# A change to a kernel

A Trainium2 kernel in raw Bass. Each change is traced through the code before it is run; then its result is given, and at the end why.

## The inputs

From the reference program:

~~~python
D_MODEL = 2048
BATCH = 1
SEQ = 256
DEPTH = 2
N_MIXERS = 2
POOL_WINDOWS = (2, 4, 8, 16)
N_POOL_GROUPS = 4
POOL_GROUP_DIM = D_MODEL // N_POOL_GROUPS
ATTN_PATTERNS = ((128, 1), (512, 4), (2048, 16))
N_ATTN_GROUPS = 3
HEAD_DIM = 128
N_SLOTS = 8
GROUP_WIDTH = N_SLOTS * HEAD_DIM
QKV_WIDTH = 3 * N_ATTN_GROUPS * GROUP_WIDTH
BLOCK = 128
N_TOTAL_HEADS = N_ATTN_GROUPS * N_SLOTS
D_FF = 4 * D_MODEL
LN_EPS = 1e-5
DEEPNORM_ALPHA = (2 * DEPTH) ** 0.25
DEEPNORM_BETA = (8 * DEPTH) ** -0.25
N_POOL_LAYERS = (DEPTH + 1) // 2
N_ATTN_LAYERS = DEPTH // 2
DEPTH_2 = 1
MIX_WIDTH = D_MODEL
SSM_WIDTH = MIX_WIDTH // 2
SSM_GROUP = 16
SSM_GROUPS = SSM_WIDTH // SSM_GROUP
SSM_STATE = 64
DT_MIN = 1e-3
DT_MAX = 1e-1
QK_NOPE_DIM = 128
QK_ROPE_DIM = 64
V_HEAD_DIM = 128
MLA_WIDTH = MIX_WIDTH - SSM_WIDTH
MLA_HEADS = MLA_WIDTH // V_HEAD_DIM
Q_LORA_RANK = D_MODEL // 4
KV_LORA_RANK = D_MODEL // 8
ROPE_THETA = 10000.0
Q_BLOCK = 128
CONV_WIDTH = 3
RMS_EPS = 1e-6
def setup_inputs(seed=0):
    out = dict(first_inputs(seed))
    for name, value in second_inputs(seed + 1).items():
        if name != "x":
            out[name + "_2"] = value
    return out
def setup_inputs(seed=0):
    import zlib
    import numpy as np
    out = dict(_drawn_inputs(seed))
    spreads = {}
    factors = {'attn_norm_w_2': 3.322,
     'ssm_lambda_re_2': 200.0,
     'ssm_lambda_im_2': 32.088,
     'ssm_log_dt_2': 35.856,
     'ssm_b_re_2': 44.576,
     'ssm_b_im_2': 45.088,
     'ssm_c_re_2': 44.448,
     'ssm_c_im_2': 44.68,
     'ssm_b_glu_2': 3.357}
    for name, (base, spread) in spreads.items():
        noise = np.random.default_rng([zlib.crc32(name.encode()), seed]).standard_normal(out[name].shape)
        drawn = base * np.exp(spread * noise) if base else spread * noise
        out[name] = __import__('jax').numpy.asarray(drawn.astype(out[name].dtype))
    for name, factor in factors.items():
        out[name] = (out[name] * factor).astype(out[name].dtype)
    return out
~~~

## The kernel

This version passes the check below. Parts that the changes do not touch are left out, as marked.

~~~python
from contextlib import ExitStack
import concourse.bass as bass
from concourse import mybir
F32 = mybir.dt.float32
F32R = mybir.dt.float32r
I32 = mybir.dt.int32
ALU = mybir.AluOpType
ACT = mybir.ActivationFunctionType
AX = mybir.AxisListType
P = 128
T = 256
D = 2048
DT = D // P
# ... lines 14 to 18 left out
N_HEADS = 8
N_GROUPS = 3
HD = 128
ROPE = 64
# ... lines 23 to 26 left out
MLA_SCALE = (HD + ROPE) ** -0.5
POOL_WINDOWS = (2, 4, 8, 16)
PAD = 16
STEP = 4
ROUND = 8
# ... lines 32 to 37 stand in the diff
for _name, _n in STAGES:
    QUAD[_name] = N_QUADS
    N_QUADS += _n
BLOCK, _b = {}, 0
for _name, _n in (("pool_in", 4), ("pool_group", 4), ("mlp0", 16), ("mlp1", 16), ("proj", 4), ("ffn", 22)):
# ... lines 43 to 57 left out
            ("mla_q_norm_w_2", 4), ("mla_kv_norm_w_2", 2), ("ssm_out_norm_w_2", 8), ("mla_out_norm_w_2", 8),
            ("ffn_conv_w_2", 3 * 2 * FF2 // P), ("ffn_conv_b_2", 2 * FF2 // P))
FEAT, N_FEAT = {}, 0
# ... lines 61 to 68 stand in the diff
    N_CONST += _n
LO0, _l = {}, 0
for _name, _n in (("mix0", 4), ("mlp0", 4), ("mix1", 4), ("attn2", 4), ("q", 1), ("kv", 1), ("mla", 2), ("ffn2", 4)):
# ... lines 72 to 88 left out
MIXER = [("proj", i) for i in range(15)]
for _i in range(8):
    MIXER.append(("mla", _i))
    if 2 <= _i <= 5:
        MIXER.append(("glu", _i - 2))
    if _i >= 6:
# ... lines 95 to 101 stand in the diff
    def __init__(self, eng, sem):
        self.eng, self.sem, self.n, self.it, self.per = eng, sem, 0, None, 0
    def __call__(self, ins):
        ins.then_inc(self.sem, 1)
        self.n += 1
    def settle(self):
        if self.it is None:
            self.eng.wait_ge(self.sem, self.n)
        else:
            self.eng.wait_ge(self.sem, self.it * self.per + self.n)
# ... lines 112 to 117 left out
def build(nc, x_t, x_rows, gain_rows, weights, ssm_compact, ssm_skip, features, consts, dist_table, ssm_lam, positions, out):
    with ExitStack() as ctx:
        def sem(name):
            return ctx.enter_context(nc.semaphore(name))
        def sb(name, shape, dt=F32, scope=ctx):
            return scope.enter_context(nc.sbuf_tensor(name, shape, dt))
# ... lines 124 to 128 left out
        row_std = sb("row_std", [P, 2])
        row_rstd = sb("row_rstd", [P, 2])
        row_square = sb("row_square", [P, 2])
        ssm_std = sb("ssm_std", [P, 2])
        ssm_rstd = sb("ssm_rstd", [P, 2])
        std = sb("std", [P, T])
        rstd = sb("rstd", [P, T])
        lam = sb("lam", [P, 3, 32])
        par = sb("par", [P, 7, 32])
        pow_re = sb("pow_re", [P, 32, ROUND])
        pow_im = sb("pow_im", [P, 32, ROUND])
# ... lines 140 to 148 stand in the diff
        sb("to_line", [P, (-((nc.sbuf_base + 31) // 32 * 32) % 512) // 4])
        raw = sb("raw", [P, SLOTS, CW])
        whi = sb("whi", [P, SLOTS, CW], F32R)
        wlo = sb("wlo", [P, SLOTS, CW], F32R)
        resid = sb("resid", [P, 2, D])
        arena = (nc.sbuf_base + 31) // 32 * 32
        def at(name, kib, shape, dt=F32):
            return nc.alloc_sbuf_tensor_at(name, shape, dt, offset=arena + int(kib * 1024))
# ... lines 157 to 198 left out
        mix_in = at("mix_in", 58, [P, 7, T])
# ... lines 200 to 202 left out
        scan_tmp = scan_room[:, 0:588].rearrange("p (k n) -> p k n", k=2)
        rest_tmp = scan_room[:, 588:784].rearrange("p (k n) -> p k n", k=2)
        cq_hi = at("cq_hi", 0, [P, 4, T], F32R)
# ... lines 206 to 219 stand in the diff
        gelu_lo = at("gelu_lo", 81, [P, 8, T], F32R)
        gate_out = at("gate_out", 32, [P, 8, T])
        ssm_tmp = at("ssm_tmp", 40, [P, 8, T])
# ... lines 223 to 227 left out
        ps = ctx.enter_context(nc.psum_tensor("ps", [P, 8, 512], F32))
        drive_dram = nc.dram_tensor("drive_tables", (PAIRS, P, 2 * P), F32, kind="Internal").ap()
        read_dram = nc.dram_tensor("read_tables", (PAIRS, P, 3 * P), F32, kind="Internal").ap()
        def half(bank, h):
            return ps[:, bank, h * T:(h + 1) * T]
# ... lines 233 to 238 left out
        def m_buf(slot, a, b):
            return m_io[:, slot % 2, a:b, :].rearrange("p a t -> p (a t)")
        def fcol(name, i):
            return feat[:, bass.ds(FEAT[name] + i, 1)]
        def ccol(name, a=0, n=None, rows=P):
            n = dict(CONSTS)[name] - a if n is None else n
            return const[0:rows, CONST[name] + a:CONST[name] + a + n]
        landed = [sem(f"landed{i}") for i in range(SLOTS)]
        hi_ready, lo_ready, chunk_used = sem("hi_ready"), sem("lo_ready"), sem("chunk_used")
        x_landed = [sem(f"x_landed{i}") for i in range(4)]
        table_landed, lam_landed, out_landed = sem("table_landed"), sem("lam_landed"), sem("out_landed")
        ones_ready = sem("ones_ready")
        x_hi_ready, x_lo_ready, resid_landed, resid_ready = sem("x_hi_ready"), sem("x_lo_ready"), sem("resid_landed"), sem("resid_ready")
        tail_done, tok_var, tok_std, tok_xc, tok_turned, tok_y, x_scaled, row_used = (
            sem(n) for n in ("tail_done", "tok_var", "tok_std", "tok_xc", "tok_turned", "tok_y", "x_scaled", "row_used"))
        rows_landed = {n: sem("rows_landed_" + n) for n in ("mix0", "mlp0", "mix1", "mlp1", "final")}
        rows_biased, rows_squared, first_rstd = sem("rows_biased"), sem("rows_squared"), sem("first_rstd")
        block_free = sem("block_free")
        down_free = sem("down_free")
        tile_summed = sem("tile_summed")
        hidden_ready, hidden_hi, hidden_lo = sem("hidden_ready"), sem("hidden_hi"), sem("hidden_lo")
        conv_start, conv_done, sig_ready = sem("conv_start"), sem("conv_done"), sem("sig_ready")
        pad_ready, summed, pooled, pooled_hi, pooled_lo = (sem(n) for n in ("pad_ready", "summed", "pooled", "pooled_hi", "pooled_lo"))
        y_hi, y_lo, powers_ready = sem("y_hi"), sem("y_lo"), sem("powers_ready")
        norm_sq, norm_var, norm_std, norm_y, norm_hi, norm_lo = (
            sem(n) for n in ("norm_sq", "norm_var", "norm_std", "norm_y", "norm_hi", "norm_lo"))
        qk_summed, v_ready = sem("qk_summed"), sem("v_ready")
        scores_done, shift_ready, exp_done, prob_ready = sem("scores_done"), sem("shift_ready"), sem("exp_done"), sem("prob_ready")
        turned, turned_copied, head_done, head_hi, head_lo = (sem(n) for n in ("turned", "turned_copied", "head_done", "head_hi", "head_lo"))
        compact_landed, skip_landed, job_ready, job_turned, job_lags, job_copied, lags_copied, inner_ready, tables_stored, inner_stored = (
            sem(n) for n in ("compact_landed", "skip_landed", "job_ready", "job_turned", "job_lags", "job_copied", "lags_copied",
                             "inner_ready", "tables_stored", "inner_stored"))
        drive_landed = [sem(f"drive_landed{i}") for i in range(3)]
        read_landed, fill_free = sem("read_landed"), sem("fill_free")
        angles_ready, trig_ready, table_ready = sem("angles_ready"), sem("trig_ready"), sem("table_ready")
        drive_done, state_copied, scan_done, scan_rest_done, y_done, y_ready = (
            sem(n) for n in ("drive_done", "state_copied", "scan_done", "scan_rest_done", "y_done", "y_ready"))
# ... lines 276 to 283 stand in the diff
                  "mla": [(m_out_copied, 4 * p + 4) for p in range(2)]}
        def norm_tmp(name):
            return {"q": q_tmp, "kv": kv_tmp, "mla": mla_tmp}[name][:]
        def norm_ps(name):
            return half({"q": 0, "kv": 1, "mla": 4}[name], 0)
# ... lines 289 to 349 left out
        def copy_y(op, hf, n, rest):
            a, k = n // 4, n % 4
            banks, tiles = (slice(4, 6), slice(0, 4)) if hf == 0 else (slice(6, 7), slice(4, 6)) if rest else (slice(7, 8), slice(6, 8))
            src = ps[32 * k:32 * k + 32, banks, :].rearrange("p n (c a x) -> p (n c) a x", c=2, a=4)[:, :, a].rearrange(
                "p c (j b) -> p c j b", j=ROUND)
            dst = y_mix[32 * a:32 * a + 32, tiles, :].rearrange("p c (b j k) -> p c k j b", j=ROUND, k=STEP)[:, :, k]
            return op(dst, src, *rest)
        @block.sync
        def _(sp):
# ... lines 359 to 373 left out
            def load_row(name):
                sp.dma_start(row[name][:], gain_rows[ROWS[name]].partition_broadcast(P)).then_inc(rows_landed[name[:-2]], 16)
# ... lines 376 to 431 left out
        def _(act):
            step = Steps(act, act_steps)
            def hi1(q, s, width=CW):
                act.wait_ge(landed[s], q * 16 + 16)
                act.wait_ge(chunk_used, q * SLOTS + (s + 1))
                act.activation(whi[:, s, 0:width], raw[:, s, 0:width], ACT.Copy).then_inc(hi_ready, 1)
# ... lines 438 to 453 left out
            def norm_root(name):
# ... lines 455 to 457 left out
                act.activation(std[:], norm_ps(name), ACT.Sqrt, scale=1.0 / (NORMS[k][1] * P), bias=ccol("rms_eps")).then_inc(norm_std, 1)
            def norm_high(name, dst_hi):
# ... lines 460 to 463 left out
                for p in range(PIECES[k]):
                    act.wait_ge(norm_y, t0 + p + 1)
                    act.activation(dst_hi[:, p * w:p * w + w, :], y[:, p * w:p * w + w, :], ACT.Copy).then_inc(norm_hi, 1)
            def row_sqrt(name, tt, eps):
                act.wait_ge(tok_var, VARIANCE[name, tt] + 1)
                act.activation(row_std[:, tt:tt + 1], row_mv[:, tt, 1:2], ACT.Sqrt, bias=ccol(eps)).then_inc(tok_std, 1)
            def x_piece(name, y, p):
# ... lines 471 to 484 left out
                act.activation(xhi[:, 4 * p:4 * p + 4, :], y[:, p % 2], ACT.Copy).then_inc(norm_hi, 1)
# ... lines 486 to 504 left out
            def table_out(j, last=False):
# ... lines 506 to 508 left out
                act.activation(drive_out[:].rearrange("p e r c -> p (e r c)"), ps[:, 2, :], ACT.Copy).then_inc(job_copied, 1)
                act.wait_ge(job_lags, j + 1)
                for i in range(STEP):
                    rows = slice(32 * i, 32 * i + 32)
# ... lines 513 to 526 left out
            def mlp(name, tables=False):
# ... lines 528 to 534 left out
                def split(g, last=False):
# ... lines 536 to 538 left out
                    act.activation(last_hi[:] if last else hid_hi[:], hid[:], ACT.Copy).then_inc(hidden_hi, 1)
# ... lines 540 to 558 left out
                    hi1(q0 + 2 * n - 1, s)
                if tables:
                    inner_store(n - 2)
                    row_sqrt(name, 0, "ln_eps")
# ... lines 563 to 569 stand in the diff
            act.activation(par[:, 1, :], par[:, 1, :], ACT.Exp).then_inc(trig_ready, 1)
            for p in range(4):
                act.wait_ge(x_landed[p], 16)
                act.activation(xhi[:, 4 * p:4 * p + 4, :], x_in[:, 4 * p:4 * p + 4, :], ACT.Copy).then_inc(x_hi_ready, 1)
# ... lines 574 to 579 left out
            act.wait_ge(angles_ready, 3)
            act.activation(par[:, 2, :], par[:, 2, :], ACT.Sin)
            act.activation(par[:, 3, :], par[:, 3, :], ACT.Sin).then_inc(trig_ready, 1)
# ... lines 583 to 586 left out
            def copy_u(b):
                wait_used(act, b)
                act.activation(u_pad[:, bass.ds(b, 1), :, PAD:PAD + T].rearrange("p a n t -> p (a n) t"),
                               block_ps(b % 2), ACT.Copy).then_inc(block_free, 1)
            def pooled_high(g):
# ... lines 592 to 594 left out
                act.activation(pool_hi[:, g % 2], win_a[:, :, PAD:PAD + T] if (4 - g) % 2 else win_b[:, :, PAD:PAD + T],
                               ACT.Copy).then_inc(pooled_hi, 1)
            def mixed_high(g):
                grp = 3 - g
                act.wait_ge(block_free, 2 + BLOCK["pool_group"] + g + 1)
                act.activation(xhi[:, 4 * grp:4 * grp + 4, :], u_pad[:, g, :, PAD:PAD + T], ACT.Copy).then_inc(y_hi, 1)
# ... lines 601 to 605 left out
            pooled_high(0)
            hi1(2, 2)
            hi1(2, 3)
# ... lines 609 to 617 stand in the diff
            copy_u(2)
            g0 = QUAD["pool_group"]
            hi1(g0, 0)
# ... lines 621 to 636 left out
            def copy_v(h):
                wait_used(act, QUAD["attn"] + 3 * h)
                act.activation(v_rows[:, h % 2].rearrange("p g t d -> p t g d"), ps[:, 0:2, 0:V_ROW].rearrange("p t (g d) -> p t g d", d=HD),
                               ACT.Copy).then_inc(v_ready, 1)
            def copy_turned(h):
                act.wait_ge(turned, h + 1)
                act.activation(prob_t[:], ps[:, 4:7, 0:384], ACT.Copy).then_inc(turned_copied, 1)
            def copy_head(h):
                act.wait_ge(head_done, h + 1)
                act.activation(heads_hi[:, bass.ds(h, 1), :].rearrange("p a t -> p (a t)"), half(7, 0), ACT.Copy).then_inc(head_hi, 1)
# ... lines 647 to 682 left out
            def square_root(tt):
                act.wait_ge(rows_squared, tt + 1)
                act.activation(row_std[:, tt:tt + 1], row_square[:, tt:tt + 1], ACT.Sqrt, scale=1.0 / D, bias=ccol("rms_eps")).then_inc(tok_std, 1)
# ... lines 686 to 693 left out
            for nb in range(4):
                act.activation(row_block(xn, 0, nb), row_block(resid, 0, nb), ACT.Copy, scale=row_rstd[:, 0:1]).then_inc(tok_xc, 1)
# ... lines 696 to 707 left out
            def copy_u(b):
                wait_used(act, *PLACE["proj", 4 * b + 3])
                for a in range(4):
                    for k in range(STEP):
                        src = block_ps(b)[32 * a:32 * a + 32].rearrange("p c (b j k) -> p c k j b", j=ROUND, k=STEP)[:, :, k]
                        dst = u_step[32 * k:32 * k + 32, 16 * b + a:16 * b + 16:4, :].rearrange("p c (j b) -> p c j b", j=ROUND)
                        ins = act.activation(dst, src, ACT.Copy)
                ins.then_inc(block_free, 1)
            def copy_in(b):
                wait_used(act, *PLACE["proj", 4 * b + 3 if b < 3 else 14])
                n = 4 if b == 2 else 3
                act.activation(mix_in[:, 4 * b - 8:4 * b - 8 + n, :], block_ps(b % 2)[:, 0:n, :], ACT.Copy).then_inc(block_free, 1)
            def copy_state(i):
                act.wait_ge(drive_done, i + 1)
                act.activation(state[:, :, 4 * i:4 * i + 4, ROUND:], ps[:, 4 + i % 4, :].rearrange("p (e r c) -> p r e c", e=4, r=2),
                               ACT.Copy).then_inc(state_copied, 1)
# ... lines 724 to 742 left out
            wait_used(act, *PLACE["proj", 14])
            norm_squares_ahead("q", mix_in[:, 0:4, :])
            copy_in(3)
            norm_squares_ahead("kv", mix_in[:, 4:6, :])
# ... lines 747 to 749 left out
            norm_high("q", cq_hi)
            norm_root("kv")
            y_copies(0, 5, 8, False)
            norm_high("kv", ckv_hi)
# ... lines 754 to 760 stand in the diff
            def exps(h):
                act.wait_ge(m_shift, h + 1)
                act.activation(m_prob_buf[:, 0:128], m_prob_buf[:, 0:128], ACT.Exp, bias=m_max[:, 0:1], scale=MLA_SCALE,
                               accum_out=m_den[:, 0:1])
                act.activation(m_prob_buf[:, 128:384], m_prob_buf[:, 128:384], ACT.Exp, bias=m_max[:, 1:2], scale=MLA_SCALE,
                               accum_out=m_den[:, 1:2]).then_inc(m_exp, 1)
            def copy_turned_mla(h):
                act.wait_ge(m_turned, h + 1)
                act.activation(m_turned_buf[:, 0:384], ps[:, 3, 0:384], ACT.Copy).then_inc(m_pt, 1)
            def copy_out(h):
                act.wait_ge(m_out, h + 1)
                act.activation(mla_out[:, h, :], half(4, 0), ACT.Copy).then_inc(m_out_copied, 1)
# ... lines 773 to 776 left out
            def gelu_high(hf):
                act.wait_ge(gelu_ready, hf + 1)
                act.activation(gelu_hi[:, 4 * hf:4 * hf + 4, :], y_mix[:, 4 * hf:4 * hf + 4, :], ACT.Copy).then_inc(gelu_hi_ready, 1)
# ... lines 780 to 812 left out
            for h in range(1, N_HEADS):
# ... lines 814 to 822 left out
                if h == 6:
                    act.wait_ge(ssm_var, 1)
                    act.activation(ssm_std[:], ps[:, 5, 0:2], ACT.Sqrt, scale=1.0 / (8 * P), bias=ccol("rms_eps")).then_inc(ssm_root, 1)
# ... lines 826 to 836 left out
            def conv_first(g, half_):
# ... lines 838 to 840 left out
                for nt in range(4):
                    i = g * 4 + (half_ * (FF2 // P) + nt)
                    ins = act.activation(conv[:, 4 * half_ + nt, :], up_sum[:, half_, nt, :], ACT.Identity,
                                         scale=fcol("ffn_conv_w_2", i + 2 * (2 * FF2 // P)), bias=fcol("ffn_conv_b_2", i))
# ... lines 845 to 848 left out
            def ffn_split(g, last=False):
# ... lines 850 to 852 left out
                act.activation(end_hi[:] if last else hid_hi[:], hid[:], ACT.Copy).then_inc(hidden_hi, 1)
# ... lines 854 to 874 left out
        def _(dve):
# ... lines 876 to 907 left out
            def add_rows(nb, bank, sem_, n):
                r = rows_of(resid, nb)
                return dve.tensor_tensor(r, r, ps[:, bank:bank + 2, :], ALU.add).then_inc(sem_, n)
            def add_half(tt, nb, bank, sem_, value):
                r = row_block(resid, tt, nb)
                dve.tensor_tensor(r, r, ps[:, bank, :], ALU.add).then_inc(sem_, 1)
# ... lines 914 to 917 left out
            def add_block(nb, bank, sem_, n, value):
                add_rows(nb, bank, sem_, n)
# ... lines 920 to 949 left out
            def tail(name, last, sem_, base, y, q, widths=(CW,) * 4, norm_at=0, lo_at=0, n_early=1, none=False):
# ... lines 951 to 996 left out
            def sum_tile(out_, q, s, bank):
                wait_used(dve, q, s)
                dve.tensor_reduce(out_[:, s, :], ps[:, bank, :].rearrange("p (h t) -> p t h", h=2), axis=AX.X, op=ALU.add).then_inc(tile_summed, 1)
            def lo4_first(name, out_, q):
                banks = FIRST_BANKS[name]
                for s in range(SLOTS):
                    if s < 2:
                        wait_used(dve, q, s)
                        dve.tensor_copy(out_[:, s, :], half(banks[s], 0)).then_inc(tile_summed, 1)
# ... lines 1006 to 1033 left out
            dve.sem_inc(lo_ready, SLOTS)
            dve.memset(ones[:], 1.0).then_inc(ones_ready, 1)
            dve.memset(win_a[:, :, 0:PAD], 0.0)
            dve.memset(win_b[:, :, 0:PAD], 0.0)
            dve.memset(u_pad[:, :, :, 0:PAD].rearrange("p a n t -> p (a n) t"), 0.0).then_inc(pad_ready, 1)
# ... lines 1039 to 1061 stand in the diff
            dt = par[:, 0, :]
            op(par[:, 1, :], lr, dt, ALU.mult)
            dve.sem_inc(angles_ready, 1)
            op(par[:, 4, :], li, dt, ALU.mult)
            for p in range(4):
                a = slice(4 * p, 4 * p + 4)
# ... lines 1068 to 1076 stand in the diff
            n_re, den, a_im = (par[:, i, :] for i in (4, 5, 6))
            tmp = par[:, 0, :]
            op(a_re, par[:, 1, :], par[:, 3, :], ALU.mult)
            op(a_im, par[:, 1, :], par[:, 2, :], ALU.mult)
# ... lines 1081 to 1083 left out
            op(tmp, li, li, ALU.mult)
            op(den, den, tmp, ALU.add)
            op(z_re, n_re, lr, ALU.mult)
            op(tmp, a_im, li, ALU.mult)
            op(z_re, z_re, tmp, ALU.add)
            op(z_im, a_im, lr, ALU.mult)
            op(tmp, n_re, li, ALU.mult)
            op(z_im, z_im, tmp, ALU.subtract)
            step(dve.reciprocal(den, den))
            step.settle()
            op(z_re, z_re, den, ALU.mult)
            op(z_im, z_im, den, ALU.mult)
# ... lines 1096 to 1107 stand in the diff
            def factor_power(k):
                times(dve, step, tmp, z_pow[:, 0, k, :], z_pow[:, 1, k, :], z_pow[:, 0, k + 1, :], z_pow[:, 1, k + 1, :], a_re, a_im, na_im)
            def pooled_mean(g):
                dve.wait_ge(summed, g + 1)
                res = (win_a if (4 - g) % 2 else win_b)[:, :, PAD:PAD + T]
                dve.scalar_tensor_tensor(out=res, in0=res, scalar=1.0 / POOL_WINDOWS[3 - g], in1=u_pad[:, g, :, PAD:PAD + T],
                                         op0=ALU.mult, op1=ALU.subtract).then_inc(pooled, 1)
            def pooled_low(g):
                dve.wait_ge(pooled_hi, g + 1)
                res = win_a if (4 - g) % 2 else win_b
                dve.tensor_tensor(pool_lo[:, g % 2], res[:, :, PAD:PAD + T], pool_hi[:, g % 2].bitcast(F32),
# ... lines 1119 to 1127 left out
            def mixed_low(g):
                grp = 3 - g
                dve.wait_ge(y_hi, g + 1)
                dve.tensor_tensor(xlo[:, 4 * grp:4 * grp + 4, :], u_pad[:, g, :, PAD:PAD + T],
# ... lines 1132 to 1135 left out
            lo1(2, 0)
            rope_angles()
            lo1(2, 1)
# ... lines 1139 to 1149 stand in the diff
            step_power(2)
            step_power(3)
            lo1(3, 1)
# ... lines 1153 to 1164 left out
            dve.sem_inc(table_ready, 1)
# ... lines 1166 to 1212 left out
            def sum_qk(h, n):
                wait_used(dve, QUAD["attn"] + 3 * h + 1 + n // 4, n % 4)
                dve.tensor_reduce(qk_t[:, n // 2, n % 2, :], ps[:, QK_BANK[n], :].rearrange("p (h t) -> p t h", h=2), axis=AX.X,
                                  op=ALU.add).then_inc(qk_summed, 1)
# ... lines 1217 to 1262 left out
            def bias_rows_of(tt):
                open_rstd("mlp1", tt)
                dve.scalar_tensor_tensor(out=resid[:, tt, :], in0=resid[:, tt, :], scalar=row_rstd[:, tt:tt + 1], in1=row["mlp1_b"][:],
                                         op0=ALU.mult, op1=ALU.add).then_inc(rows_biased, 1)
# ... lines 1267 to 1295 left out
            def lo_mixer(i0, i1):
                for c in MIXER[i0:i1]:
                    lo1(*PLACE[c], MIXER_WIDTH[c[0]] if c[0] in MIXER_WIDTH else CW)
            def steps_of(hf, j0, j1):
                scan_steps(dve, step, scan_tmp, 16 * hf, SCAN_DVE, j0, j1)
            def close_scan(hf):
                for s0 in range(0, SCAN_DVE, 6):
# ... lines 1303 to 1317 stand in the diff
                step.settle()
                step(dve.tensor_reduce(m_max[:, 0:1], m_prob_buf[:, 0:128], AX.X, ALU.max))
                step(dve.tensor_reduce(m_max[:, 1:2], m_prob_buf[:, 128:384], AX.X, ALU.max))
                step.settle()
                dve.tensor_scalar(m_max[:], m_max[:], -MLA_SCALE, None, ALU.mult).then_inc(m_shift, 1)
            def softmax_out(h):
                dve.wait_ge(m_exp, h + 1)
# ... lines 1325 to 1327 left out
                dve.tensor_scalar(m_prob_buf[:, 128:384], m_prob_buf[:, 128:384], m_den[:, 1:2], None, ALU.mult).then_inc(m_prob, 1)
# ... lines 1329 to 1344 left out
            def gate_y(i):
                a = slice(2 * i, 2 * i + 2)
                dve.wait_ge(glu_sig, i + 1)
                dve.sem_inc(fill_free, 1)
# ... lines 1349 to 1385 left out
            lo_mixer(16, 17)
            scan_levels(dve, step, scan_tmp, 16, SCAN_DVE)
            close_scan(1)
# ... lines 1389 to 1404 stand in the diff
                gelu_out(hf)
            for hf in range(2):
# ... lines 1407 to 1415 stand in the diff
                lo_mixer(2 * h + 18, 2 * h + 20)
                if 2 <= h <= 5:
                    gated_low(h - 2)
# ... lines 1419 to 1423 left out
            norm("mla", "mla_out_norm_w_2", mla_out, mla_hi, mla_lo)
# ... lines 1425 to 1509 left out
        def _(pool):
# ... lines 1511 to 1513 left out
            for g in range(4):
# ... lines 1515 to 1517 left out
                src, shift = u_pad[:, g], 1
# ... lines 1519 to 1522 left out
                while shift < w:
                    dst = bufs[n % 2]
# ... lines 1525 to 1527 left out
                    src, shift, n = dst, shift * 2, n + 1
                assert (src is win_a) == ((4 - g) % 2 == 1)
                head = src[:, :, PAD:2 * PAD]
                pool.tensor_tensor(head, head, ccol("count", PAD * grp, PAD).unsqueeze(1).to_broadcast([P, 4, PAD]),
                                   ALU.mult).then_inc(summed, 1)
# ... lines 1533 to 1535 left out
            pool.sem_inc(inner_stored, 16)
            pool.sem_inc(tables_stored, 48)
            pool.sem_inc(job_copied, 1)
            pool.sem_inc(lags_copied, 1)
            pool.wait_ge(table_ready, 1)
            step.settle()
            with pool.Fori(0, JOBS) as j:
# ... lines 1543 to 1545 left out
                for e in range(2):
                    tile = bass.ds(j * 2 + e, 1)
                    def product(first, table, n, both, wide):
                        a, b = job_tmp[:, 0, :, 0:n, :], job_tmp[:, 1, :, 0:n, :]
                        src = compact[:, e, first:first + 2, :]
# ... lines 1551 to 1556 left out
                        for g in range(2):
                            rows = slice(64 * g, 64 * g + 64)
# ... lines 1559 to 1566 left out
                pool.sem_inc(job_ready, 1)
                pool.wait_ge(lags_copied, j + 2)
                pool.wait_ge(skip_landed, j * 16 + 16)
                pool.tensor_tensor(inner_out[:], inner_out[:], lag_out[:], ALU.add).then_inc(inner_ready, 1)
                step.leave(JOBS)
            tmp, c_last = par[:, 0, :], (c_pow[:, 0, STEP, :], c_pow[:, 2, STEP, :])
# ... lines 1573 to 1592 left out
            pool.sem_inc(powers_ready, 1)
            rest = 16 - SCAN_DVE
            for hf in range(2):
# ... lines 1596 to 1602 left out
                pool.sem_inc(scan_rest_done, 1)
# ... lines 1604 to 1608 left out
        def _(pe):
            pe.sem_inc(chunk_used, SLOTS)
            pe.sem_inc(block_free, 2)
            pe.sem_inc(down_free, 4)
            pe.sem_inc(head_lo, 1)
# ... lines 1614 to 1619 left out
            def tile(o, s, off, stride, kts, xh, xl, x_ready=None):
                for k in range(kts):
                    if x_ready is not None and k % 4 == 0:
                        pe.wait_ge(x_ready[0], x_ready[1] + k // 4 + 1)
                    c = slice(off + k * stride, off + k * stride + P)
                    ins = three(o, whi[:, s, c], wlo[:, s, c], xh[:, k, :], xl[:, k, :], k == 0, k == kts - 1)
                return ins
# ... lines 1627 to 1636 left out
            def wide_tile(q, s, bank, n_used):
# ... lines 1638 to 1640 left out
                wide_low(q, s, ps[:, bank, :], range(DT)).then_inc(chunk_used, n_used)
# ... lines 1642 to 1701 left out
            def turn_x(name, src, sem_, value, n_free):
# ... lines 1703 to 1709 left out
                            ins = pe.transpose(block_ps(TURNED_IN[name][nb])[:, i, tt * P:tt * P + P], src[:, tt, c], ccol("ident"))
# ... lines 1711 to 1827 left out
            def v_part(h, j):
# ... lines 1829 to 1835 left out
                def columns(k):
                    return slice((k - 4 * j) * V_ROW, (k - 4 * j + 1) * V_ROW)
# ... lines 1838 to 1946 left out
            def read_out(hf):
# ... lines 1948 to 1951 left out
                for e in range(16):
                    i = 16 * hf + e
                    o = ps[:, 4 + 2 * hf + e // 8, e % 8 * 64:e % 8 * 64 + 64]
                    pe.matmul(o, read_tab[:, e, 2, :], u_step[:, i, :], start=True, stop=False)
# ... lines 1956 to 1964 stand in the diff
                q, s = PLACE["proj", i]
                quad_tile(q, i // 4 % 2, i % 4, s, 1)
            block_first("attn2", QUAD["mixer"], n0 + 1)
# ... lines 1968 to 1976 left out
                proj_tile(i)
            read_out(0)
            for i in range(13, 15):
# ... lines 1980 to 2016 stand in the diff
                for b in range(3):
                    ins = pe.transpose(ps[:, 3, b * P:(b + 1) * P], m_prob_buf[:, b * P:(b + 1) * P], ccol("ident"))
                ins.then_inc(m_turned, 1)
            def mla_mix(h):
                pe.wait_ge(m_pt, h + 1)
                pt, v = m_turned_buf, m_buf(h, 3, 4)
                pe.matmul(ps[:, 4, 0:128], v[:, 0:HD], pt[:, 0:128], start=True, stop=True)
                pe.matmul(ps[:, 4, 128:256], v[:, 0:HD], pt[:, 128:256], start=True, stop=False)
                pe.matmul(ps[:, 4, 128:256], v[:, HD:2 * HD], pt[:, 256:384], start=False, stop=True).then_inc(m_out, 1)
# ... lines 2026 to 2042 left out
            def out_ready(kind, i):
# ... lines 2044 to 2049 left out
                elif i < 2:
                    pe.wait_ge(norm_lo, LO0["mla"] + i + 1)
# ... lines 2052 to 2062 left out
            def ssm_squares():
                pe.wait_ge(ssm_sq, 4)
                pe.wait_ge(rope_ready, N_HEADS + 1)
                for tt in range(2):
                    for k in range(8):
# ... lines 2068 to 2083 stand in the diff
                    mla_turn(h)
                    fill(h, 0)
                    mla_mix(h)
# ... lines 2087 to 2130 left out
def shape_constants():
    import numpy as np
    t = np.zeros((P, N_CONST), np.float32)
    def put(name, a):
        t[:a.shape[0], CONST[name]:CONST[name] + a.shape[1]] = a
    put("ident", np.eye(P))
    far = 1e37
    dist = np.zeros((P, 3 * 384), np.float32)
    lag = np.arange(T)[:, None] - np.arange(T)[None, :]
    for g, (window, dil) in enumerate(((128, 1), (512, 4), (2048, 16))):
        ok = (lag >= 0) & (lag <= window) & (lag % dil == 0)
        d = np.where(ok, lag, far)
        dist[:, 384 * g:384 * g + 128] = d[:P, :P]
        dist[:, 384 * g + 128:384 * g + 384] = d[P:, :]
    c = np.where(lag >= 0, 0.0, -far)
# ... lines 2146 to 2162 stand in the diff
def pack_weights(i):
    import numpy as np
    def columns(w, kts=DT):
        n = CW // kts
        return w.reshape(kts, P, -1, n).transpose(2, 1, 0, 3).reshape(-1, P, CW)
    def rows(w):
        return w.reshape(-1, 4, P, w.shape[1] // 512, 512).transpose(0, 3, 2, 1, 4).reshape(-1, P, CW)
    def mlp(up, down):
        u, d = columns(up).reshape(-1, 4, P, CW), rows(down).reshape(-1, 4, P, CW)
# ... lines 2172 to 2182 left out
    def blocks(w):
        return w.reshape(-1, 4, P, w.shape[1] // 512, 512).transpose(3, 0, 2, 1, 4).reshape(-1, P, CW)
    pool_out = i["pool_w_out"][0].reshape(4, 512, D)[::-1].reshape(D, D)
    parts = [columns(i["pool_w_in"][0]).reshape(4, 4, P, CW)[::-1].reshape(-1, P, CW),
             np.concatenate([rows(i["pool_w_group"][0, 3 - g]) for g in range(4)]),
             blocks(pool_out), mlp(i["mlp_w_up"][0], i["mlp_w_down"][0])]
    qkv = columns(i["attn_w_qkv"][0]).reshape(3, N_GROUPS, N_HEADS, P, CW).transpose(2, 1, 0, 3, 4)
    attn = np.zeros((N_HEADS, 3, 4, P, CW), np.float32)
    v = qkv[:, :, 2].reshape(N_HEADS, N_GROUPS, P, 4, 4, HD).transpose(0, 3, 2, 4, 1, 5)
    attn[:, 0, :, :, 0:4 * V_ROW] = v.reshape(N_HEADS, 4, P, 4 * V_ROW)
    attn[:, 1] = qkv[:, 0:2, 0:2].reshape(N_HEADS, 4, P, CW)
    attn[:, 2, 0:2] = qkv[:, 2, 0:2]
# ... lines 2195 to 2204 stand in the diff
    return np.concatenate(parts)
def pack_ssm(i):
    import numpy as np
    compact, skip = np.zeros((P, PAIRS, 4, 16), np.float32), np.zeros((PAIRS, STEP, 32, STEP, 32), np.float32)
    for n, part in enumerate(("re", "im")):
        b, c = i[f"ssm_b_{part}_2"][0].reshape(PAIRS, P, 16), i[f"ssm_c_{part}_2"][0].transpose(0, 2, 1).reshape(PAIRS, P, 16)
# ... lines 2211 to 2247 left out
~~~

## The check

Each version is built for the chip and then run in the instruction-level simulator with its race detector on. The run must end, and the outputs must be finite and agree with the reference within bounds. A version can fail by a data race, a semaphore race, a deadlock, NaN or inf, wrong values, a read of memory that it has not written, or a refusal by the build. The simulator fills memory that was never written with NaN and refuses most reads of bytes that still belong to an earlier tile.

## Change 1, to the kernel above

~~~diff
--- before.py
+++ after.py
@@ -32,6 +32,7 @@
 PAIRS = 32
 JOBS = 16
 SCAN_DVE = 12
+TWO_PI = 6.283185307179586
 STAGES = (("pool_in", 4), ("pool_group", 1), ("pool_out", 4), ("mlp0", 32), ("attn", 24), ("attn_out", 2),
           ("mlp1", 32), ("mixer", 11), ("ffn", 33))
 QUAD, N_QUADS = {}, 0
@@ -61,8 +62,8 @@
 for _name, _n in FEATURES:
     FEAT[_name] = N_FEAT
     N_FEAT += _n
-CONSTS = (("ident", P), ("causal", 384), ("slope", 24), ("sel", ROPE), ("rot", ROPE),
-          ("count", 4 * PAD), ("freq", 1), ("ln_eps", 1), ("rms_eps", 1))
+CONSTS = (("ident", P), ("causal", 384), ("slope", 24), ("twin", P),
+          ("count", 4 * PAD), ("freq", 1), ("turns", 1), ("quarter", 1), ("right", 1), ("sign", 1), ("ln_eps", 1), ("rms_eps", 1))
 CONST, N_CONST = {}, 0
 for _name, _n in CONSTS:
     CONST[_name] = N_CONST
@@ -95,7 +96,7 @@
         MIXER.append(("out_ssm", _i - 6))
 MIXER += [("out_ssm", i) for i in range(2, 8)] + [("out_mla", i) for i in range(8)] + [("none", 0)]
 PLACE = {c: (QUAD["mixer"] + i // SLOTS, i % SLOTS) for i, c in enumerate(MIXER)}
-MIXER_WIDTH = {"mla": 1280, "none": 16}
+MIXER_WIDTH = {"mla": 1536, "none": 16}
 FILL = {c: n for n, c in enumerate([("glu", i) for i in range(4)] + [("out_ssm", i) for i in range(4)]
                                   + [("out_mla", i) for i in range(4)])}
 class Steps:
@@ -140,9 +141,9 @@
         hop = sb("hop", [P, 4, 3, 32])
         c_pow = sb("c_pow", [P, 3, STEP + 1, 32])
         z_pow = sb("z_pow", [P, 3, STEP, 32])
-        rope_cos = sb("rope_cos", [ROPE, T])
-        rope_sin = sb("rope_sin", [ROPE, T])
-        pos_i = rope_cos[:].bitcast(I32)
+        rope_wave = sb("rope_wave", [P, T])
+        sb("spare", [P, T])
+        pos_i = rope_wave[:].bitcast(I32)
         row_max = sb("row_max", [P, 2])
         row_den = sb("row_den", [P, 2])
         m_max, m_den = row_max, row_den
@@ -206,14 +207,14 @@
         cq_lo = at("cq_lo", 4, [P, 4, T], F32R)
         ckv_hi = at("ckv_hi", 8, [P, 2, T], F32R)
         ckv_lo = at("ckv_lo", 10, [P, 2, T], F32R)
-        m_io = at("m_io", 12, [P, 2, 6, T])
+        m_io = at("m_io", 12, [P, 2, 4, T])
         q_tmp = at("q_tmp", 12, [P, 4, T])
         kv_tmp = at("kv_tmp", 18, [P, 2, T])
         y_mix = at("y_mix", 24, [P, 8, T])
         m_prob_buf = at("m_prob_buf", 58, [P, 384])
         m_turned_buf = at("m_turned_buf", 59.5, [P, 384])
-        k_rope = at("k_rope", 61, [ROPE, T])
-        rope_a = at("rope_a", 62, [ROPE, T])
+        k_rope = at("k_rope", 61, [P, T])
+        k_waved = at("k_waved", 62, [P, T])
         mla_out = at("mla_out", 50, [P, 8, T])
         gelu_tmp = at("gelu_tmp", 65, [P, 8, T])
         gelu_hi = at("gelu_hi", 73, [P, 8, T], F32R)
@@ -276,8 +277,8 @@
         ssm_sq, ssm_var, ssm_root, ssm_high, ssm_low, y_other = (sem(n) for n in ("ssm_sq", "ssm_var", "ssm_root", "ssm_high", "ssm_low", "y_other"))
         gelu_sq, gelu_arg, gelu_sig, gelu_ready, gelu_hi_ready, gelu_lo_ready, glu_sig, gated = (
             sem(n) for n in ("gelu_sq", "gelu_arg", "gelu_sig", "gelu_ready", "gelu_hi_ready", "gelu_lo_ready", "glu_sig", "gated"))
-        m_q, m_q_copied, m_kv_copied, rope_done, rope_ready, m_score, m_shift, m_exp, m_prob, m_turned, m_pt, m_out, m_out_copied = (
-            sem(n) for n in ("m_q", "m_q_copied", "m_kv_copied", "rope_done", "rope_ready", "m_score", "m_shift", "m_exp", "m_prob",
+        m_q, m_q_copied, m_kv_copied, k_wave_ready, rope_done, rope_ready, m_score, m_shift, m_exp, m_prob, m_turned, m_pt, m_out, m_out_copied = (
+            sem(n) for n in ("m_q", "m_q_copied", "m_kv_copied", "k_wave_ready", "rope_done", "rope_ready", "m_score", "m_shift", "m_exp", "m_prob",
                              "m_turned", "m_pt", "m_out", "m_out_copied"))
         act_steps, dve_steps, pool_steps = sem("act_steps"), sem("dve_steps"), sem("pool_steps")
         source = {"q": [(block_free, 2 + BLOCK["proj"] + 3)], "kv": [(block_free, 2 + BLOCK["proj"] + 4)],
@@ -563,7 +564,7 @@
                     table_out(n - 1, True)
                     inner_store(n - 1)
             act.dma_start(lam[:], ssm_lam).then_inc(lam_landed, 16)
-            act.dma_start(pos_i, positions.partition_broadcast(ROPE)).then_inc(lam_landed, 16)
+            act.dma_start(pos_i, positions.partition_broadcast(P)).then_inc(lam_landed, 16)
             act.wait_ge(lam_landed, 32)
             act.activation(par[:, 0, :], lam[:, 2, :], ACT.Exp).then_inc(trig_ready, 1)
             act.wait_ge(angles_ready, 1)
@@ -609,9 +610,8 @@
             copy_u(1)
             hi1(3, 0)
             hi1(3, 1)
-            act.wait_ge(angles_ready, 5)
-            act.activation(rope_sin[:], rope_sin[:], ACT.Sin)
-            act.activation(rope_cos[:], rope_cos[:], ACT.Sin).then_inc(trig_ready, 1)
+            act.wait_ge(angles_ready, 4)
+            act.activation(rope_wave[:], rope_wave[:], ACT.Sin, scale=ccol("sign")).then_inc(trig_ready, 1)
             pooled_high(1)
             hi1(3, 2)
             hi1(3, 3)
@@ -754,7 +754,7 @@
             y_copies(0, 8, 16, True)
             def copy_q(h):
                 act.wait_ge(m_q, h + 1)
-                act.activation(m_buf(h, 0, 2), ps[:, 0, :], ACT.Copy).then_inc(m_q_copied, 1)
+                act.activation(m_buf(h, 0, 1), half(0, 0), ACT.Copy).then_inc(m_q_copied, 1)
             def copy_kv(h):
                 wait_used(act, *PLACE["mla", h])
                 act.activation(m_buf(h, 2, 4), ps[:, 1, :], ACT.Copy).then_inc(m_kv_copied, 1)
@@ -1039,23 +1039,23 @@
             def op(out_, a, b_, o):
                 step(dve.tensor_tensor(out_, a, b_, o))
                 step.settle()
-            def reduce_angle(out_, angle, tmp, quarter):
+            def reduce_angle(out_, angle, tmp, turns, quarter, right):
                 def ts(o, a, s1, s2, o1, o2=ALU.bypass):
                     step(dve.tensor_scalar(o, a, s1, s2, o1, o2) if s2 is not None else dve.tensor_scalar(o, a, s1, None, o1))
                     step.settle()
-                two_pi = 6.283185307179586
+                two_pi = TWO_PI
                 c1 = 6.28125
                 c2 = 0.0019350051879882812
                 c3 = two_pi - c1 - c2
                 magic = 12582912.0
-                ts(tmp, angle, 1.0 / two_pi, 0.25 if quarter else 0.0, ALU.mult, ALU.add)
+                ts(tmp, angle, turns, quarter, ALU.mult, ALU.add)
                 ts(tmp, tmp, magic, None, ALU.add)
                 ts(tmp, tmp, magic, None, ALU.subtract)
                 for n, c in enumerate((c1, c2, c3)):
                     step(dve.scalar_tensor_tensor(out=out_, in0=tmp, scalar=-c, in1=angle if n == 0 else out_, op0=ALU.mult, op1=ALU.add))
                     step.settle()
-                ts(out_, out_, two_pi / 4 if quarter else 0.0, 3.1415925, ALU.add, ALU.min)
-                ts(out_, out_, -3.1415925, None, ALU.max)
+                ts(out_, out_, right, None, ALU.add)
+                ts(out_, out_, 3.1415925, -3.1415925, ALU.min, ALU.max)
             dve.wait_ge(lam_landed, 32)
             lr, li = lam[:, 0, :], lam[:, 1, :]
             dve.wait_ge(trig_ready, 1)
@@ -1068,9 +1068,9 @@
                 dve.wait_ge(x_hi_ready, p + 1)
                 dve.tensor_tensor(xlo[:, a, :], x_in[:, a, :], xhi[:, a, :].bitcast(F32), ALU.subtract).then_inc(x_lo_ready, 1)
             lo4(0)
-            reduce_angle(par[:, 2, :], par[:, 4, :], par[:, 5, :], False)
+            reduce_angle(par[:, 2, :], par[:, 4, :], par[:, 5, :], 1.0 / TWO_PI, 0.0, 0.0)
             dve.sem_inc(angles_ready, 1)
-            reduce_angle(par[:, 3, :], par[:, 4, :], par[:, 5, :], True)
+            reduce_angle(par[:, 3, :], par[:, 4, :], par[:, 5, :], 1.0 / TWO_PI, 0.25, TWO_PI / 4)
             dve.sem_inc(angles_ready, 1)
             dve.wait_ge(trig_ready, 3)
             a_re, na_im, z_re, nz_im, z_im = c_pow[:, 0, 1, :], c_pow[:, 2, 1, :], *(z_pow[:, i, STEP - 1, :] for i in range(3))
@@ -1096,12 +1096,12 @@
             step(dve.tensor_scalar(nz_im, z_im, -1.0, None, ALU.mult))
             step(dve.tensor_scalar(na_im, a_im, -1.0, None, ALU.mult))
             step.settle()
-            rope_tmp, rope_angle = std[0:ROPE, :], rstd[0:ROPE, :]
+            rope_tmp, rope_angle = std[:], rstd[:]
             def rope_angles():
                 step(dve.tensor_copy(rope_angle, pos_i))
                 step.settle()
                 dve.wait_ge(table_landed, 48)
-                step(dve.tensor_scalar(rope_angle, rope_angle, ccol("freq", rows=ROPE), None, ALU.mult))
+                step(dve.tensor_scalar(rope_angle, rope_angle, ccol("freq"), None, ALU.mult))
                 step.settle()
             def step_power(k):
                 times(dve, step, tmp, c_pow[:, 0, k, :], c_pow[:, 2, k, :], c_pow[:, 0, k - 1, :], c_pow[:, 2, k - 1, :], a_re, a_im, na_im)
@@ -1139,11 +1139,9 @@
             pooled_mean(0)
             lo1(2, 2)
             pooled_low(0)
-            reduce_angle(rope_sin[:], rope_angle, rope_tmp, False)
+            reduce_angle(rope_wave[:], rope_angle, rope_tmp, ccol("turns"), ccol("quarter"), ccol("right"))
             dve.sem_inc(angles_ready, 1)
             lo1(2, 3)
-            reduce_angle(rope_cos[:], rope_angle, rope_tmp, True)
-            dve.sem_inc(angles_ready, 1)
             lo1(3, 0)
             step(dve.memset(c_pow[:, 0, 0, :], 1.0))
             step(dve.memset(c_pow[:, 2, 0, :], 0.0))
@@ -1303,15 +1301,15 @@
                     scan_carry(dve, step, scan_tmp, 16 * hf + s0, 6)
                 scan_shift(dve, step, 16 * hf, SCAN_DVE)
                 dve.sem_inc(scan_done, 1)
-            def rope(n, dst):
-                dve.wait_ge(rope_done, n + 1)
-                bank = 5 if n else 3
-                step(dve.tensor_tensor(rope_a[:], ps[0:ROPE, bank, 0:T], rope_cos[:], ALU.mult))
-                step(dve.tensor_tensor(dst, ps[0:ROPE, bank, T:2 * T], rope_sin[:], ALU.mult))
-                step.settle()
-                dve.tensor_tensor(dst, dst, rope_a[:], ALU.add).then_inc(rope_ready, 1)
+            def wave_k():
+                dve.wait_ge(trig_ready, 4)
+                dve.tensor_tensor(k_waved[:], mix_in[:, 6, :], rope_wave[:], ALU.mult).then_inc(k_wave_ready, 1)
+            def rope_k():
+                dve.wait_ge(rope_done, 1)
+                dve.tensor_copy(k_rope[:], half(3, 0)).then_inc(rope_ready, 1)
             def rope_head(h):
-                rope(h + 1, m_buf(h, 4, 5)[0:ROPE, :])
+                dve.wait_ge(m_q, h + 1)
+                dve.tensor_tensor(m_buf(h, 1, 2), half(5, 0), rope_wave[:], ALU.mult).then_inc(rope_ready, 1)
             def softmax_in(h):
                 dve.wait_ge(m_score, h + 1)
                 step(dve.tensor_tensor(m_prob_buf[:, 0:384], ps[:, 2, 0:384], ccol("causal"), ALU.add))
@@ -1389,16 +1387,16 @@
             lo_mixer(17, 19)
             norm("q", "mla_q_norm_w_2", mix_in[:, 0:4, :], cq_hi, cq_lo)
             norm("kv", "mla_kv_norm_w_2", mix_in[:, 4:6, :], ckv_hi, ckv_lo)
-            dve.wait_ge(trig_ready, 4)
-            rope(0, k_rope[:])
+            wave_k()
+            rope_k()
             dve.wait_ge(y_done, 2)
             for n in range(16):
                 ins = copy_y(dve.tensor_copy, 1, n, ())
             ins.then_inc(y_other, 1)
             rope_head(0)
             gelu_in(0)
+            rope_head(1)
             softmax_in(0)
-            rope_head(1)
             softmax_out(0)
             gelu_in(1)
             for hf in range(2):
@@ -1407,9 +1405,9 @@
                 gelu_low(hf)
             lo_mixer(19, 20)
             for h in range(1, N_HEADS):
-                softmax_in(h)
                 if h < N_HEADS - 1:
                     rope_head(h + 1)
+                softmax_in(h)
                 softmax_out(h)
                 if 2 <= h <= 5:
                     gate_y(h - 2)
@@ -1956,9 +1954,9 @@
                     pe.matmul(o, read_tab[:, e, 0, :], state[:, 0, i, 0:64], start=False, stop=False)
                     ins = pe.matmul(o, read_tab[:, e, 1, :], state[:, 1, i, 0:64], start=False, stop=True)
                 ins.then_inc(y_done, 1)
-            def rope(src, bank=5):
-                pe.matmul(ps[0:ROPE, bank, 0:T], ccol("sel"), src, start=True, stop=True)
-                pe.matmul(ps[0:ROPE, bank, T:2 * T], ccol("rot"), src, start=True, stop=True).then_inc(rope_done, 1)
+            def twin_k():
+                pe.wait_ge(k_wave_ready, 1)
+                pe.matmul(half(3, 0), ccol("twin"), k_waved[:], start=True, stop=True).then_inc(rope_done, 1)
             def proj_tile(i):
                 if i % 4 == 0:
                     pe.wait_ge(block_free, n0 + i // 4 + 1)
@@ -1980,37 +1978,38 @@
                 proj_tile(i)
             norm("q", mix_in)
             norm("kv", mix_in)
-            rope(mix_in[:, 6, :], 3)
             read_out(1)
+            twin_k()
             def project_q(h):
                 q, s = PLACE["mla", h]
                 chunk(q, s)
+                if h:
+                    pe.wait_ge(m_q_copied, h)
+                    pe.wait_ge(rope_ready, h + 1)
                 for j in range(2):
-                    ins = tile(half(0, j), s, j * ROPE, 192, 4, cq_hi, cq_lo)
+                    ins = tile(half(5 * j, 0), s, j * P, 256, 4, cq_hi, cq_lo)
                 ins.then_inc(m_q, 1)
             def project_kv(h):
                 s = PLACE["mla", h][1]
-                tile(half(1, 0), s, 768, 256, 2, ckv_hi, ckv_lo)
+                tile(half(1, 0), s, 1024, 256, 2, ckv_hi, ckv_lo)
                 for tt in range(2):
                     o = ps[:, 1, T + tt * HD:T + (tt + 1) * HD]
                     for k in range(2):
-                        c, t = slice(768 + k * 256 + P, 768 + k * 256 + 256), slice(tt * P, tt * P + P)
+                        c, t = slice(1024 + k * 256 + P, 1024 + k * 256 + 256), slice(tt * P, tt * P + P)
                         pe.matmul(o, ckv_hi[:, k, t], whi[:, s, c], start=k == 0, stop=False)
                         pe.matmul(o, ckv_hi[:, k, t], wlo[:, s, c], start=False, stop=False)
                         ins = pe.matmul(o, ckv_lo[:, k, t], whi[:, s, c], start=False, stop=k == 1)
                 ins.then_inc(chunk_used, 1)
-            def rope_q(h):
+            def mla_scores(h):
                 pe.wait_ge(m_q_copied, h + 1)
-                rope(m_buf(h, 1, 2))
-            def mla_scores(h):
                 pe.wait_ge(m_kv_copied, h + 1)
                 pe.wait_ge(rope_ready, h + 2)
-                q, k, turned_q = m_buf(h, 0, 1), m_buf(h, 2, 3), m_buf(h, 4, 5)
+                q, waved_q, k = m_buf(h, 0, 1), m_buf(h, 1, 2), m_buf(h, 2, 3)
                 for qt in range(2):
                     o = ps[:, 2, 128 * qt:128 + 256 * qt]
                     t, keys = slice(qt * P, qt * P + P), slice(0, P + P * qt)
                     pe.matmul(o, q[:, t], k[:, keys], start=True, stop=False)
-                    ins = pe.matmul(o, turned_q[0:ROPE, t], k_rope[:, keys], start=False, stop=True)
+                    ins = pe.matmul(o, waved_q[:, t], k_rope[:, keys], start=False, stop=True)
                 ins.then_inc(m_score, 1)
             def mla_turn(h):
                 pe.wait_ge(m_prob, h + 1)
@@ -2068,16 +2067,13 @@
                         ins = pe.matmul(ps[:, 5, tt:tt + 1], ssm_tmp[:, k, tt * P:tt * P + P], ones[:, 0:1], start=k == 0, stop=k == 7)
                 ins.then_inc(ssm_var, 1)
             pe.wait_ge(norm_lo, LO0["kv"] + 1)
-            pe.wait_ge(rope_ready, 1)
             project_q(0)
             project_kv(0)
             pe.wait_ge(y_ready, 1)
-            rope_q(0)
             project_q(1)
             for h in range(N_HEADS):
                 mla_scores(h)
                 if h < N_HEADS - 1:
-                    rope_q(h + 1)
                     project_kv(h + 1)
                 if h < N_HEADS - 2:
                     project_q(h + 2)
@@ -2146,17 +2142,15 @@
     put("causal", np.concatenate([c[:P, :P], c[P:, :]], axis=1))
     n = N_GROUPS * N_HEADS
     put("slope", np.broadcast_to(-np.exp2(-8.0 * np.arange(1, n + 1) / n) / ATTN_SCALE, (P, n)))
-    sel, rot, h = np.zeros((P, ROPE)), np.zeros((P, ROPE)), ROPE // 2
-    for i in range(ROPE):
-        sel[ROPE + i, i] = 1.0
-    for i in range(h):
-        rot[ROPE + h + i, i] = -1.0
-        rot[ROPE + i, h + i] = 1.0
-    put("sel", sel)
-    put("rot", rot)
+    put("twin", np.tile(np.eye(ROPE), (2, 2)))
     put("count", np.broadcast_to(np.concatenate([w / np.minimum(np.arange(1, PAD + 1), w) for w in POOL_WINDOWS]), (P, 4 * PAD)))
     f = 10000.0 ** (-np.arange(0, ROPE, 2) / ROPE)
-    put("freq", np.concatenate([f, f])[:, None])
+    put("freq", np.concatenate([f, f, f, f])[:, None])
+    cosine = np.arange(P)[:, None] < ROPE
+    put("turns", np.full((P, 1), 1.0 / TWO_PI))
+    put("quarter", np.where(cosine, 0.25, 0.0))
+    put("right", np.where(cosine, TWO_PI / 4, 0.0))
+    put("sign", np.where(np.arange(P)[:, None] // (ROPE // 2) == 2, -1.0, 1.0))
     t[:, CONST["ln_eps"]] = LN_EPS
     t[:, CONST["rms_eps"]] = RMS_EPS
     return t, dist
@@ -2195,10 +2189,12 @@
     parts += [attn.reshape(-1, P, CW), blocks(i["attn_w_out"][0])[[0, 2, 1, 3, 4, 5, 6, 7]], mlp(i["mlp_w_up"][1], i["mlp_w_down"][1])]
     w = i["w_in_2"][0]
     mla = np.zeros((N_HEADS, P, CW), np.float32)
-    mla[:, :, 0:768] = i["mla_w_uq_2"][0].reshape(4, P, N_HEADS, 192).transpose(2, 1, 0, 3).reshape(N_HEADS, P, 768)
-    mla[:, :, 768:1280] = i["mla_w_ukv_2"][0].reshape(2, P, N_HEADS, 256).transpose(2, 1, 0, 3).reshape(N_HEADS, P, 512)
+    uq = i["mla_w_uq_2"][0].reshape(4, P, N_HEADS, 192)
+    uq = np.concatenate([uq, uq[..., 160:192], uq[..., 128:160]], axis=3)
+    mla[:, :, 0:1024] = uq.transpose(2, 1, 0, 3).reshape(N_HEADS, P, 1024)
+    mla[:, :, 1024:1536] = i["mla_w_ukv_2"][0].reshape(2, P, N_HEADS, 256).transpose(2, 1, 0, 3).reshape(N_HEADS, P, 512)
     w_out = i["w_out_2"][0]
-    chunks = {"proj": np.concatenate([columns(w[:, 0:1792]), columns(w[:, 1728:1856])]), "mla": mla,
+    chunks = {"proj": np.concatenate([columns(w[:, 0:1792]), columns(np.concatenate([w[:, 1792:1856], w[:, 1824:1856], w[:, 1792:1824]], axis=1))]), "mla": mla,
               "glu": columns(i["ssm_w_glu_2"][0], 8), "out_ssm": blocks(w_out[0:1024]), "out_mla": blocks(w_out[1024:2048]),
               "none": np.zeros((1, P, CW), np.float32)}
     parts += [np.stack([chunks[kind][n] for kind, n in MIXER]), ffn(i["ffn_w_up_2"][0], i["ffn_w_down_2"][0])]
~~~

### Trace

1. Hunks, in order.
- `TWO_PI` is added. In `CONSTS`, `sel` and `rot` become `twin`, and `turns`, `quarter`, `right`, `sign` are added.
- The `mla` width goes from 1280 to 1536.
- `rope_cos`/`rope_sin` become `rope_wave` [P,T] plus a spare.
- `m_io` goes from 6 to 4 parts, `k_rope` is [P,T], and `k_waved` is at 62.
- Semaphore `k_wave_ready` is new.
- ACT: positions are broadcast to P, one Sin has a column scale, and `copy_q` copies only `half(0, 0)`.
- DVE: `reduce_angle` takes columns, `wave_k`/`rope_k` are new, `rope_head` reads bank 5 directly, and rope_head(h+1) moves before softmax_in(h).
- PE: `twin_k` is in bank 3, `project_q` writes banks 0 and 5, `rope_q` is gone, and the wait on `rope_ready` 1 is gone.
- Host: the constants and the packing of `mla` and of proj chunk 14.

2. Do the constants move the arena? Old columns: 128+384+24+64+64+64+3 = 731, 2924 bytes. New: 128+384+24+128+64+7 = 735, 2940 bytes. Both round up to 2944 at 32 bytes. `rope_wave` and the spare each take 1 KiB per partition, as the two old tiles did. Nothing moves.

3. Is the rotation still right? The query columns after 128 are [x1, x2, x2, x1], 32 each. `rope_wave` is cosine on rows 0-63 and sine above, with `sign` -1 on rows 64-95. The product is [x1c, x2c, -x2s, x1s]. Proj chunk 14 has the same layout for k. `np.tile(np.eye(ROPE), (2, 2))` adds rows i and i+64 and gives [x1c-x2s, x2c+x1s] twice. The dot product over 128 rows is q rotated times k rotated, which matches the old `sel`/`rot` form.

4. Angles: `ts(tmp, angle, turns, quarter, ...)` takes two fp32 [P,1] scalars, which the Trainium skill's VectorE page allows when the dtypes agree. The range stays within ±3.1415925, and a scale of ±1 keeps it there. `angles_ready` reaches 1 after par 1, 2 and 3 after the two par reductions, and 4 after the rope reduction, so ACT's wait at 4 is met only once `reduce_angle` has settled. DVE had passed `table_landed` 48 by then, so `ccol("sign")` is in place for ACT. `trig_ready` reaches 4 with that Sin, and `wave_k` waits for 4.

5. Weight offsets: tile j reads columns j*128 + k*256 with k to 3, ending at 1024. The kv part reads 1024 + k*256 up to 1536. This agrees with the packed ranges and with `MIXER_WIDTH`.

6. Memory overlays: `m_io` spans 12 to 20 KiB, slot 0 at 12-16 and slot 1 at 16-20, over `q_tmp` and `kv_tmp`. Their last users are the norms, which `project_q(0)` follows through `norm_lo`. `k_waved` at 62-63 lies on `mix_in[:, 4]`, last used by norm kv, ahead of `wave_k` on DVE. Its source `mix_in[:, 6, :]` is at 64-65, so the two are apart. `k_rope` at 61 covers `mix_in[:, 3]`, finished earlier.

7. The loop for bank reuse. project_q(1) waits `m_q_copied` 1 and `rope_ready` 2 (rope_k and rope_head(0)), so both readers of head 0 are done. project_q(7), issued at h = 5, waits 7 and 8. Generally `rope_ready` h+1 means rope_head(h-1) has finished. Deadlock? DVE runs rope_head(1), needing `m_q` 2, before softmax_in(0). PE issues project_q(1) before mla_scores(0), and it needs rope_head(0), already earlier on DVE. In the middle, rope_head(4) before softmax_in(3) needs project_q(4), issued at h = 2 after scores(2). The last, rope_head(7), needs project_q(7) from h = 5. No cycle appears in the printed lines; ACT's order for copy_q is left out. For slots, project_q(h+2) follows mla_scores(h) on PE, whose matmuls complete in order, so the waved part of slot h%2 is free.

8. Which bank does project_q(0) touch, and who used it before? The new line is `tile(half(5 * j, 0), s, j * P, 256, ...)`; for j = 1 that is bank 5, columns 0-255. At h = 0 the added waits are skipped by `if h:`. Bank 5 earlier held the output of read_out(0): `o = ps[:, 4 + 2 * hf + e // 8, ...]`, with e 8 to 15 in bank 5. `copy_y` for hf 0 reads `banks = slice(4, 6)`, all 32-row groups across n 0 to 15.

9. When do those reads end? ACT's order is printed: `norm_high("q", cq_hi)`, `norm_root("kv")`, `y_copies(0, 5, 8, False)`, `norm_high("kv", ckv_hi)`, then `y_copies(0, 8, 16, True)`. The body of `y_copies` is left out. Its arguments match copy_y's hf 0 and the range of n, and PE's guard is `y_ready`. So copies 8 to 15 (a = 2 and 3, partitions 64-127) read banks 4 and 5 after the kv high parts are written.

10. What does PE wait for before project_q(0)? `pe.wait_ge(norm_lo, LO0["kv"] + 1)` needs DVE's low part for kv, which needs `norm_hi` from norm_high("kv"). That ACT instruction comes before `y_copies(0, 8, 16, True)`, so it says nothing about it. The chunk wait concerns mixer item 15. DVE makes low parts of items 17 and 18 before norm("q"), so their high parts precede norm_high("q") on ACT, also too early.

11. Could `twin_k` order it? It waits `k_wave_ready`, incremented by `wave_k`, which follows norm kv on DVE and waits `trig_ready` 4, long met. No ACT event after copies 8 to 15 lies behind it. The removed wait on `rope_ready` 1 would not have helped either: rope_k depends on `twin_k` alone.

12. The guard `pe.wait_ge(y_ready, 1)` still stands after project_q(0) and project_kv(0). Before the change those wrote only banks 0 and 1, and the first head write into bank 5 was `rope_q(0)`, behind the guard. Now the j = 1 matmuls write bank 5 before it. This leaves a PE write and ACT reads of the same bytes, in partitions 64-127, with nothing ordering them. The Trainium skill's PSUM page adds that two engines in one bank and quadrant at once collide. Sixteen small ACT copies are slow enough that a real overlap is likely; if PE wins, y_mix gets query values.

13. Remaining: `ssm_squares` writes bank 5 after `rope_ready` 9, which is rope_head(7), so later users of bank 5 are guarded. Bank 3 for `twin_k` is read by rope_k before `mla_turn(0)`, held through `rope_ready` 2 in mla_scores(0).

14. Weighing: arithmetic, counts, layout and slots hold. The one fault is project_q(0)'s write of `half(5, 0)` ahead of the `y_ready` wait while ACT still reads bank 5. A race detector should report it on any schedule, before wrong numbers are compared. The doubt lies only in the left-out body of `y_copies`. The forecast is a data race on PSUM bank 5.

Verdict before the run: it fails with a data race (chance of passing: 5 in 100).

### Result

The version failed with a data race.

~~~text
PsumBankConflict: PSUM bank conflict (core 0): PE WRITE(ps) and the earlier Activation READ(ps) both use PSUM bank 5, partitions 0-31, and nothing orders them: the earlier instruction is Activation instruction #913 and engine PE is only synchronized with Activation instructions through #908.
Prior Instruction I-1911 : ACT Activation out=[dt.float32@y_mix_107_set+196608:[[2048, 32], [256, 4], [4, 8], [32, 8]]] in=[dt.float32@ps_set+2240:[[4096, 32], [256, 4], [1, 64]], 0, 1, 0] func=ActivationFunctionType.Copy 
Current Instruction I-12481 :  PE Matmult out=[dt.float32@ps_set+2560:[[4096, 128], [1, 256]]] in=[dt.float32r@cq_hi_100_set:[[1024, 128], [1, 256]], dt.float32r@whi_set+6272:[[8192, 128], [1, 128]]] start_tensor_calc=True stop_tensor_calc=False tile_size=(128, 128) tile_position=(0, 0) 
~~~

## Trying a fix

Step 12 found it. The PE write at 2560 is `half(5, 0)` from `project_q(0)`; Activation #913 reads from 2240, copy n = 12 of hf 0 (a = 3, k = 0: partitions 0-31). `pe.wait_ge(y_ready, 1)` must precede `project_q(0)`.

~~~diff
--- before.py
+++ after.py
@@ -2068,7 +2068,7 @@
                 ins.then_inc(ssm_var, 1)
             pe.wait_ge(norm_lo, LO0["kv"] + 1)
+            pe.wait_ge(y_ready, 1)
             project_q(0)
             project_kv(0)
-            pe.wait_ge(y_ready, 1)
             project_q(1)
             for h in range(N_HEADS):
~~~

`y_ready` guarded the first head write into bank 5 before the change, in `rope_q(0)`, and now does so again. `y_copies(0, 8, 16, True)` stands before `copy_q` and likely waits only for `read_out(0)`, so no cycle is expected. Later bank 5 writes wait for `m_q_copied` and `rope_ready`. The risk is a second fault hidden by this one, in the unprinted order of `copy_q` on ACT or in the wider packing. Chance of passing: 88 in 100.

The patched version passed the check.

The pass bears out the forecast; the patched version was not run on a chip. The patch cures the fault. It gives up an overlap: the bank 0 and bank 1 tiles of `project_q(0)` and `project_kv(0)` now wait for `y_ready` too.

"Later bank 5 writes wait for `m_q_copied` and `rope_ready`" misses `ssm_squares`, which waits for `ssm_sq` and `rope_ready`. What `y_copies` waits for was a guess at left-out lines. The line that increments `y_ready` is not printed either; that it follows copies 8 to 15 was inferred, and the pass agrees with it.

## Why change 1 failed

The rule is the message's and the PSUM page's: a TensorE write and a ScalarE read that share a bank and a quadrant need an order between them, whether or not their columns overlap. Here they do overlap.

Before the change head 0 wrote only banks 0 and 1 ahead of the guard, and `rope_q(0)` touched bank 5 behind it. The missing order is in the code, so a chip is exposed too: an overlap collides, and an early PE write corrupts `y_mix`.

The trace in hindsight. The forecast was right. Steps 8, 10, 11 and 12 decided it: bank 5, the waits that do not cover the unfinished copies, and the guard that came too late.

Step 9 is false in "partitions 64-127) read banks 4 and 5". The source rows are `32 * k:32 * k + 32`, so copies 8 to 15 read all of partitions 0-127; a = 2, 3 picks columns, and 64-127 are destination rows. Step 12 repeats it: "in partitions 64-127". The true overlap in bank 5 is columns 128-255 on all partitions. Step 12 also says "Sixteen small ACT copies"; `y_copies(0, 8, 16, True)` leaves eight.

Step 9 inferred the unseen body of `y_copies`; the message shows one of those reads.

To carry over. When a tile's output moves to another PSUM bank, check its first loop trip against that bank's previous readers, especially where `if h:` skips the new waits and the old guard stands after the call.
